# A change to a kernel

A Trainium2 kernel in Tile. Each change is traced through the code before it is run; then its result is given, and at the end why.

## The inputs

From the reference program:

~~~python
D_MODEL = 1024
BATCH = 1
SEQ = 2048
DEPTH = 1
DEC_BATCH = 8
DEC_SEQ = 4
PAST_LEN = 16384
PAGE_SIZE = 128
A_HEAD_DIM = 64
A_HEADS = D_MODEL // A_HEAD_DIM
A_WIDTH = A_HEADS * A_HEAD_DIM
A_DECAY_LORA = 64
A_ICL_LORA = 64
A_GN_EPS = 64e-5
B_HEADS = 4
B_QK_DIM = D_MODEL // 8
B_V_DIM = 2 * B_QK_DIM
B_QK_WIDTH = B_HEADS * B_QK_DIM
B_V_WIDTH = B_HEADS * B_V_DIM
RET_CHUNK = 128
ROPE_BASE = 10000.0
LN_EPS = 1e-5
SHIFT_WIDTH = 3 * A_WIDTH + A_DECAY_LORA + A_ICL_LORA
IN_SPLITS = (A_WIDTH, A_WIDTH, A_WIDTH, A_DECAY_LORA, A_ICL_LORA,
             A_WIDTH,
             B_QK_WIDTH, B_QK_WIDTH, B_V_WIDTH, B_V_WIDTH,
             D_MODEL, D_MODEL)
IN_WIDTH = sum(IN_SPLITS)
DEEPNORM_ALPHA = (2.0 * DEPTH) ** 0.25
DEEPNORM_BETA = (8.0 * DEPTH) ** -0.25
kernel_name = 'rwkv7_retention_gated_hybrid_step'
~~~

The reference program's inputs, by name, type and shape:

~~~text
x_prompt: float32 [1, 2048, 1024]
x_sample: float32 [8, 4, 1024]
c_prompt: float32 [1, 1024]
c_sample: float32 [8, 1024]
state_shift: float32 [1, 8, 3200]
state_wkv: float32 [1, 8, 16, 64, 64]
state_ret: float32 [1, 8, 4, 128, 256]
w_ada: float32 [1, 1024, 3072]
b_ada: float32 [1, 3072]
w_in: float32 [1, 1024, 9344]
mu_shift: float32 [1, 3200]
w0: float32 [1, 1024]
w_decay_up: float32 [1, 64, 1024]
a0: float32 [1, 1024]
w_icl_up: float32 [1, 64, 1024]
k_k: float32 [1, 1024]
k_a: float32 [1, 1024]
r_k: float32 [1, 16, 64]
gn_a_gain: float32 [1, 1024]
gn_a_bias: float32 [1, 1024]
w_out: float32 [1, 1024, 1024]
ln_gain: float32 [1, 1024]
ln_bias: float32 [1, 1024]
~~~

## The kernel

This version passes the check below. Parts that the changes do not touch are left out, as marked.

~~~python
import heapq
import math
from contextlib import ExitStack, contextmanager
import numpy as np
import concourse.bass as bass
import concourse.tile as tile
from concourse import mybir
F32 = mybir.dt.float32
F32R = mybir.dt.float32r
F16 = mybir.dt.float16
I32 = mybir.dt.int32
AF = mybir.ActivationFunctionType
# ... lines 13 to 16 left out
MUL, ADD, SUB, MAX = ALU.mult, ALU.add, ALU.subtract, ALU.max
D = 1024
NK = D // 128
SEG = 512
JT = 256
C = JT // 64
# ... lines 23 to 27 left out
ND = NDEC * TDEC
# ... lines 29 to 31 left out
ALPHA = 2.0 ** 0.25
LN_EPS = 1e-5
# ... lines 34 to 48 stand in the diff
WARM = 0
AH = (((0,0),(1,0)),((2,0),),((3,0),),((4,0),),((0,1),(1,1)),((2,1),),((3,1),),((4,1),))
RUN = 2
UPO = 700
JBN = 3, 2, 2, 2, 2
JB=dict(zip(("AR", "W", "UV", "BT", "Z"), JBN))
# ... lines 55 to 82 left out
    lev = []
# ... lines 84 to 98 left out
    sc = 128.0 ** -0.5
# ... lines 100 to 115 left out
    half = 64
# ... lines 117 to 123 left out
    cp, sp = table(np.arange(seq))
# ... lines 125 to 128 left out
def host_layout(x_prompt, x_sample, c_prompt, c_sample, state_shift, state_wkv, state_ret, w_ada, b_ada, w_in,
                mu_shift, w0, w_decay_up, a0, w_icl_up, k_k, k_a, r_k, gn_a_gain, gn_a_bias, w_out, ln_gain, ln_bias):
    ac = np.ascontiguousarray
    A = np.asarray
    seq = x_prompt.shape[1]
    ns = seq // SEG
# ... lines 135 to 137 left out
    xs = A(x_sample).transpose(1, 0, 2).reshape(ND, D)
# ... lines 139 to 144 left out
    keep = np.r_[0:5248, 6272:9344]
    wf = w[:, keep].reshape(2, 4, 128, 65, 128)
# ... lines 147 to 188 left out
_PSTRIDE = 1 << 24
# ... lines 190 to 207 left out
    def unsqueeze(self, i):
        return self._new(np.expand_dims(self.v, i), lambda a: a.unsqueeze(i))
    def broadcast_to(self, shape):
        return self._new(np.broadcast_to(self.v, shape), lambda a: a.broadcast_to(shape))
    def rearrange(self, pat, **kw):
        left, right = (self._terms(x) for x in pat.split("->"))
        size = dict(kw)
        for term, n in zip(left, self.v.shape):
            unknown = [x for x in term if x not in size]
            known = int(np.prod([size[x] for x in term if x in size]))
            for x in unknown:
                size[x] = n // known
        v = self.v.view()
        assert [x for t in left for x in t] == [x for t in right for x in t]
        v.shape = tuple(int(np.prod([size[x] for x in t])) for t in right)
        return self._new(v, lambda a: a.rearrange(pat, **kw))
# ... lines 224 to 246 left out
        p0, f0 = divmod(off, _PSTRIDE)
        p1, f1 = p0 + 1, f0 + 1
# ... lines 249 to 260 left out
        self.tag, self.shape, self.dt, self.name, self.whole = tag, shape, dt, name, whole
# ... lines 262 to 269 left out
        self.first = self.last = None
# ... lines 271 to 274 left out
class Tag:
    def __init__(self, pool, tag, bufs, psum):
        self.pool, self.tag, self.bufs, self.psum = pool, tag, bufs, psum
# ... lines 278 to 281 left out
    def prepare(self):
        ends, self.conc = [], []
        for i, t in enumerate(self.order):
# ... lines 285 to 287 left out
            heapq.heappush(ends, t.last.num)
            self.conc.append(len(ends))
        self.need = max(self.conc)
        assert self.need <= self.bufs, (self.pool.name, self.tag, self.need)
        self.conc = np.array(self.conc)
    def fits(self, t):
        if not self.free:
# ... lines 295 to 301 stand in the diff
        for i in ahead:
            if i > j:
                if n + int(self.conc[j:i].max()) > self.bufs:
# ... lines 305 to 321 left out
    def __init__(self, plan, name, bufs, space=None):
        self.plan, self.name, self.bufs, self.space = plan, name, bufs, space
        self.tags = {}
    def tile(self, shape, dt, tag=None, name=None, bufs=None):
        key = tag or name
        if key not in self.tags:
            self.tags[key] = Tag(self, key, bufs or self.bufs, self.space is PSUM)
        t = VTile(self.tags[key], list(shape), dt, name or key, self.space is PSUM)
        return t.view
class Op:
    __slots__ = ("bundle", "eng", "after", "fn", "succ", "npred", "ready", "new", "tiles", "prio", "sig", "num", "occ", "lat", "start", "name", "lab")
# ... lines 333 to 343 left out
class Plan:
# ... lines 345 to 352 left out
        self.reserve = ()
    @contextmanager
    def bundle(self):
        self.open = []
        yield
        if len(self.open) > 1:
            self.open[0].bundle = self.open[1:]
        self.open = None
    def pool(self, name, bufs, space=None):
        p = VPool(self, name, bufs, space)
        self.pools.append(p)
        return p
    def add(self, eng, method, a, kw):
        outs, ins = [], []
        for k, x in list(enumerate(a)) + list(kw.items()):
# ... lines 368 to 371 left out
            else:
                ins.append(x)
        op = Op()
        op.after = []
        op.bundle = ()
# ... lines 377 to 382 stand in the diff
            b = x.box()
            for q, c in x.t.writes:
# ... lines 385 to 446 left out
        self.reserve = ()
# ... lines 448 to 451 left out
    def cost(self, eng, method, a, kw, outs, ins):
# ... lines 453 to 459 left out
        if eng == "PE":
            r = kw["lhsT"] if "lhsT" in kw else kw["in_"]
            K, M = r.v.shape[0], int(np.prod(r.v.shape[1:]))
# ... lines 463 to 465 left out
        ps = any(x.t.whole for x in outs + ins)
# ... lines 467 to 494 left out
    def schedule(self):
# ... lines 496 to 522 left out
        while n < total:
# ... lines 524 to 606 left out
            for g in woken:
                if g.free and g.waiting:
                    w, g.waiting = sorted(g.waiting, key=lambda o: o.prio), []
# ... lines 610 to 624 left out
        first = av[0][0]
# ... lines 626 to 670 left out
        self.shape, self.at, self.dt = (part(K), part(M)), (r0, c0), dt
# ... lines 672 to 684 left out
        self.shape, self.free, self.start, self.last, self.used, self.passes = None, 0.0, 0.0, 0.0, [], 0
# ... lines 686 to 702 left out
        self.shape, self.start, self.last, self.free, self.used, self.passes = q.shape, st, q.stream, end, [q.at], q.passes
# ... lines 704 to 710 left out
class Mixer:
    def __init__(self, ctx, tc, i, o, seq, dseg):
        self.tc, self.i, self.o = tc, i, o
        pl = self.pl = Plan(tc, ctx)
        nc = self.nc = pl
        self.T, self.V, self.A, self.G = nc.tensor, nc.vector, nc.scalar, nc.gpsimd
        self.ns = seq // SEG
        self.dseg = dseg
        pool = pl.pool
        self.cp = pool("cp", 1)
        self.up = pool("up", 1)
        self.ww = pool("ww", NWB)
        self.t5p = pool("t5", NT5)
        self.fxp = pool("fx", NFX)
        self.t3p = pool("t3", NT3)
        self.t2p = pool("t2", NT2)
# ... lines 727 to 733 stand in the diff
        self.pp = pool("pp", NPP, space=PSUM)
        self.sm = pool("sm", NSM, space=PSUM)
        self.ch = pool("ch", 1, space=PSUM)
        self.yy = pool("yy", 1, space=PSUM)
        self.mg = {}
        self.begin = None
        self.first, self.early, self.turn = {}, {}, []
# ... lines 741 to 744 left out
    def t5(self, shape=(128, 512), dt=F32):
        return self.t5p.tile(list(shape), dt, tag="t5", name="t5")
    def fx(self, shape=(128, 512), dt=F32):
        return self.fxp.tile(list(shape), dt, tag="fx", name="fx")
# ... lines 749 to 761 stand in the diff
        cp, i, nc = self.cp, self.i, self.nc
        c1 = lambda shape, name, dt=F32: cp.tile(list(shape), dt, name=name)
        cT = c1((128, NK, 9), "cT")
        self.pl.queue = []
        nc.sync.dma_start(out=cT, in_=i["cT"])
        self.vec = c1((128, NVEC), "vec")
# ... lines 768 to 771 left out
        self.act(th, cT, AF.Tanh, scale=0.5)
        self.V.scalar_tensor_tensor(out=self.sct[:, :, 0:9], in0=th, scalar=1.0, in1=cT, op0=ADD, op1=MUL)
        self.V.tensor_scalar(out=self.sct[:, :, 0:9], in0=self.sct[:, :, 0:9], scalar1=0.5, scalar2=None, op0=MUL)
        self.ident = self.cc("id")
# ... lines 776 to 778 left out
        self.V.tensor_scalar(out=ba, in0=ba, scalar1=1.0, scalar2=None, op0=ADD)
# ... lines 780 to 787 left out
    def setup2(self):
        self.vdram = self.drp.tile([ND, D], F32, name="vdram")
        self.gdram = self.drp.tile([9, D], F32, name="gdram")
        cp, i, nc = self.cp, self.i, self.nc
        c1 = lambda shape, name, dt=F32: cp.tile(list(shape), dt, name=name)
        v = self.vv
        self.omu = c1((128, NSB), "omu")
        self.V.tensor_scalar(out=self.omu, in0=v("mu"), scalar1=-1.0, scalar2=1.0, op0=MUL, op1=ADD)
        self.hw0 = c1((128, 8), "hw0")
        self.V.tensor_scalar(out=self.hw0, in0=v("w0"), scalar1=0.5, scalar2=None, op0=MUL)
        self.ha0 = c1((128, 8), "ha0")
        self.V.tensor_scalar(out=self.ha0, in0=v("a0"), scalar1=0.5, scalar2=None, op0=MUL)
        self.hka = c1((128, 8), "hka")
        self.V.tensor_scalar(out=self.hka, in0=v("ka"), scalar1=0.5, scalar2=None, op0=MUL)
        self.oka = c1((128, 8), "oka")
        self.V.tensor_scalar(out=self.oka, in0=v("ka"), scalar1=-0.5, scalar2=1.0, op0=MUL, op1=ADD)
# ... lines 804 to 807 left out
        self.id16 = c1((128, 64), "id16", F16)
        self.V.tensor_copy(out=self.id16[0:64], in_=self.ident[0:64, 0:64])
        self.V.tensor_copy(out=self.id16[64:128], in_=self.ident[64:128, 64:128])
        self.bones = c1((128, 128), "bones", F32R)
        self.lev = c1((128, 6, 64), "lev", F16)
        lv = self.t5()
        nc.sync.dma_start(out=lv, in_=i["lev"])
# ... lines 815 to 823 stand in the diff
        self.lastp = c1((128, NSB), "lastp")
        self.sc = c1((128, NPAIR, HD), "sc")
        self.G.memset(self.sc, 0.0)
        self.sret = c1((128, NH_B, 256), "sret")
        self.G.memset(self.sret, 0.0)
# ... lines 829 to 831 left out
    def vv(self, name, n=None):
        o = VOFF[name]
        w = {"mu": NSB, "ba": 16, "sel": 9}.get(name, 8)
        return self.vec[:, o:o + w] if n is None else self.vec[:, o + n:o + n + 1]
# ... lines 836 to 841 left out
        ps = self.ps()[:, 0:256]
# ... lines 843 to 850 left out
        self.A.copy(out=a, in_=ps)
        ps = self.ps()[:, 0:18].rearrange("p (e n) -> p e n", e=2)
        for e in range(2):
            self.T.matmul(ps[:, e], lhsT=a[:, e * 128:(e + 1) * 128], rhs=self.vv("sel"), start=True, stop=True)
        self.V.tensor_tensor(out=self.ada[:, k::8, :], in0=ps,
                             in1=self.vv("ba")[:, k::8].unsqueeze(2).broadcast_to([128, 2, 9]), op=ADD)
# ... lines 857 to 876 left out
    def hilo(self, hi, lo, src, eng=None):
        self.A.copy(out=hi, in_=src)
        (eng or self.V).tensor_tensor(out=lo, in0=src, in1=hi.bitcast(F32), op=SUB)
# ... lines 880 to 921 left out
    def ahead(self, n, g):
        new = lambda tag: self.jb.tile([128, 512], F32R, tag=tag, name="w0", bufs=JB[tag])
        blk = FIRST[n]
        kw = {}
        if n == 2:
            t = self.jb.tile([128, 2, 512], F32R, tag="W", name="w0", bufs=JB["W"])
# ... lines 928 to 934 left out
                self.wfirst[n] = self.ww.tile([128, 2, 2, 512], F32R, tag="ww", name="ww")
            kw = dict(hi=self.wfirst[n][:, g, 0], lo=self.wfirst[n][:, g, 1])
        self.first[blk, g] = self.split(self.i["wf"][blk, g], **kw)
        if g == 0 and n > 2:
            self.early[blk] = (self.ch, self.yy)[n - 3].tile([128, 512], F32, tag=("ch", "yy")[n - 3], name="pp")
    def split(self, src, hi, lo, gate=None):
        raw = self.fx()
        self.nc.sync.dma_start(out=raw, in_=src)
        if gate is not None:
            g = self.t2()
            self.nc.sync.dma_start(out=g, in_=self.gdram[0:1, gate * 256:(gate + 1) * 256].broadcast_to([128, 256]))
            r = raw.rearrange("p (k c) -> p k c", k=2)
            self.G.tensor_tensor(out=r, in0=r, in1=g.unsqueeze(1).broadcast_to([128, 2, 256]), op=MUL)
# ... lines 948 to 957 stand in the diff
                self.split(src, w[:, g, 0], w[:, g, 1])
            if keep:
# ... lines 960 to 973 stand in the diff
                k = g * 4 + k4
                ks = slice(k4 * 128, (k4 + 1) * 128)
# ... lines 976 to 981 stand in the diff
                        self.pl.hold = None
        if dec:
            t = self.tiny(ND)
            for j in range(2):
                self.A.copy(out=t[:, j * 16:(j + 1) * 16], in_=pts[j][:, 256 - 256 * j:272 - 256 * j])
            self.nc.sync.dma_start(out=self.ddram[:, dst], in_=t)
# ... lines 988 to 1000 stand in the diff
        if s == self.ns - 1:
            p, c0, n = parts[-1]
            self.V.tensor_copy(out=self.lastp[:, b:b + 1], in_=p[:, n - 1:n])
        return y
    def lora_seg(self, s):
# ... lines 1006 to 1008 left out
        for w in range(2):
            L = self.j1.tile([128, 512], F32R, tag="lora%d" % w, name="lora")
# ... lines 1011 to 1014 left out
    def lora_weights(self, p):
        self.pl.hold = self.lwop
        raw = self.t2((128, 2, 128))
        self.nc.sync.dma_start(out=raw, in_=self.i["wl"][p, :, 0:2])
        self.pl.hold = None
        w = self.jb.tile([128, 4, 128], F32R, tag="lw", name="lw")
        self.A.copy(out=w[:, 0:2], in_=raw)
        self.G.tensor_tensor(out=w[:, 2:4], in0=raw, in1=w[:, 0:2].bitcast(F32), op=SUB)
        return w
    def lora_up(self, ps, w, which, cols):
        x = self.lora[which]
# ... lines 1026 to 1032 stand in the diff
        for (p, c0, n) in self.proj(s, gb, dg):
            t = self.t5()
            self.act(t[:, 0:n], p, AF.Tanh, scale=0.5)
            self.V.scalar_tensor_tensor(out=out[:, c0:c0 + n], in0=t[:, 0:n], scalar=1.0, in1=out[:, c0:c0 + n],
                                        op0=ADD, op1=MUL)
    def rstd(self, var, eps, n, P=128):
        V = self.V
# ... lines 1040 to 1045 left out
        self.G.tensor_tensor(out=y, in0=x, in1=self.mhalf[0:P, 0:n], op=ALU.pow)
# ... lines 1047 to 1049 left out
        self.T.matmul(ps, lhsT=self.bones, rhs=hi, start=True, stop=False)
        self.T.matmul(ps, lhsT=self.bones, rhs=lo, start=False, stop=True)
    def pair_inputs(self, s, p):
        lw = self.lora_weights(p)
# ... lines 1054 to 1056 left out
        sq = self.t5()
        self.act(sq, k, AF.Square, scale=self.vv("kk", p))
        ps = self.ps()
        self.headsum(ps, sq, self.t5(dt=F32R), self.t5(dt=F32R))
        self.V.tensor_scalar(out=sq, in0=ps, scalar1=1e-24, scalar2=None, op0=MAX)
# ... lines 1062 to 1074 stand in the diff
        r3, k3, v2, kn3 = c3(r[:, cs]), k[:, cs], v[:, cs], c3(kn[:, cs])
        ps = self.ps()
        th, ta = self.t2(), self.t2()
        with self.pl.bundle():
            self.pl.reserve = (th, ta)
# ... lines 1080 to 1085 left out
        G.tensor_scalar(out=sg[:, :, 1:65], in0=c3(th), scalar1=1.0, scalar2=1.0, op0=ADD, op1=MUL)
# ... lines 1087 to 1089 left out
        V.tensor_tensor_scan(out=cu.rearrange("p c t -> p (c t)"), data0=self.cc("scan"),
                             data1=sg.rearrange("p c t -> p (c t)"), initial=0.0, op0=MUL, op1=ADD)
        P = self.t2((128, C, 65))
        self.act(P, cu, AF.Exp, scale=-0.5 * CDEC)
        PL = self.jb.tile([128, C], F32, tag="PL", name="PL")
        G.tensor_copy(out=PL, in_=P[:, :, 64])
        Pi = self.t2()
        self.act(c3(Pi), cu[:, :, 1:65], AF.Exp, scale=0.5 * CDEC)
        AR = self.jb.tile([128, C, 128], F32, tag="AR", name="AR", bufs=JB["AR"])
        BK = self.j1.tile([128, C, 128], F32, tag="BK", name="BK")
        V.tensor_tensor(out=AR[:, :, 0:64], in0=kn3, in1=P[:, :, 0:64], op=MUL)
        V.tensor_tensor(out=AR[:, :, 64:128], in0=r3, in1=P[:, :, 1:65], op=MUL)
        kka = self.t2()
        V.scalar_tensor_tensor(out=c3(kka), in0=c3(ta), scalar=1.0, in1=kn3, op0=ADD, op1=MUL)
        km = self.t2()
        G.tensor_scalar(out=km, in0=ta, scalar1=self.hka[:, p:p + 1], scalar2=self.oka[:, p:p + 1], op0=MUL, op1=ADD)
        G.tensor_tensor(out=km, in0=km, in1=k3, op=MUL)
        for h in range(2):
            R = slice(h * 64, h * 64 + 64)
# ... lines 1109 to 1113 left out
        V.scalar_tensor_tensor(out=rk, in0=r[:, cs], scalar=self.vv("rk", p), in1=km, op0=MUL, op1=MUL)
        ps = self.ps()
        self.headsum(ps[:, 0:JT], rk, self.t2(dt=F32R), self.t2(dt=F32R))
        bv = self.jb.tile([128, JT], F32, tag="bv", name="bv")
        V.tensor_tensor(out=bv, in0=ps[:, 0:JT], in1=v2, op=MUL)
        UV = self.jb.tile([128, C, 2, 64], F32, tag="UV", name="UV", bufs=JB["UV"])
        ps = self.ps()
        pv = ps[:, 0:JT].rearrange("p (q t) -> p q t", q=2)
        self.pl.reserve = (UV,)
        for q in range(2):
            T.transpose(out=pv[:, q], in_=v2[:, q * 128:(q + 1) * 128], identity=self.ident)
        for e in range(2):
            for h in range(2):
                A.copy(out=UV[64 - h * 64:128 - h * 64, e::2, h, :], in_=pv[e * 64:e * 64 + 64, :, h * 64:h * 64 + 64])
        ps = self.ps().rearrange("p (c t) -> p c t", c=C)
        for c in range(C):
            T.transpose(out=ps[:, c], in_=BK[:, c], identity=self.ident)
        BT = self.jb.tile([128, C, 128], F32, tag="BT", name="BT", bufs=JB["BT"])
# ... lines 1132 to 1243 stand in the diff
        self.V.tensor_tensor(out=t, in0=t, in1=self.ob[p % 2][:, cs], op=ADD)
        mh, ml = self.mtile(p % 2)
        self.A.copy(out=mh[:, cs], in_=t)
        G.tensor_tensor(out=ml[:, cs], in0=t, in1=mh[:, cs].bitcast(F32), op=SUB)
    def decode(self):
        V, A, G, T, nc = self.V, self.A, self.G, self.T, self.nc
        HS = (slice(0, 64), slice(64, 128))
# ... lines 1251 to 1274 left out
        pl = [p8(self.ps()[:, 0:256]) for _ in range(2)]
# ... lines 1276 to 1288 left out
        V.tensor_scalar(out=P, in0=P, scalar1=1.0, scalar2=None, op0=ADD)
# ... lines 1290 to 1293 left out
        self.act(Pi, P, AF.Exp, scale=0.5 * CDEC)
        self.act(P, P, AF.Exp, scale=-0.5 * CDEC)
        k = mixed(8, 8)
        kn = d8()
        V.tensor_tensor(out=kn, in0=k, in1=vb("kk"), op=MUL)
        sq = d8()
        self.act(sq, kn, AF.Square)
        ps = p8(self.ps()[:, 0:256])
        T.matmul(ps, lhsT=self.bones.bitcast(F32), rhs=sq, start=True, stop=True)
        V.tensor_scalar(out=sq, in0=ps, scalar1=1e-24, scalar2=None, op0=MAX)
        self.act(sq, sq, AF.Ln, scale=2.0 ** 20)
# ... lines 1305 to 1477 left out
    def groupnorm(self, Y3, n):
        V = self.V
        st = self.tiny(24)
        mv = self.tiny(8)
        for c in range(n):
            V.bn_stats(out=st[:, c * 6:c * 6 + 6], in_=Y3[:, c])
            V.bn_aggr(out=mv[:, 2 * c:2 * c + 2], in_=st[:, c * 6:c * 6 + 6])
        rs = self.rstd(mv[:, 1:2 * n:2], GN_EPS, n)
        yc = self.t3((128, n, 64))
        V.tensor_tensor(out=yc, in0=Y3, in1=mv[:, 0:2 * n:2].unsqueeze(2).broadcast_to([128, n, 64]), op=SUB)
        V.tensor_tensor(out=yc, in0=yc, in1=rs.unsqueeze(2).broadcast_to([128, n, 64]), op=MUL)
        return yc
    def rotary(self, parts, out):
        V = self.V
        co, si = self.rope
        for p, c0, n in parts:
            cs = slice(c0, c0 + n)
            t = self.t5()
            V.tensor_tensor(out=out[:, cs], in0=p, in1=co[:, cs], op=MUL)
            V.tensor_tensor(out=t[64:128, 0:n], in0=p[0:64], in1=si[0:64, cs], op=MUL)
            V.tensor_tensor(out=t[0:64, 0:n], in0=p[64:128], in1=si[64:128, cs], op=MUL)
            V.tensor_tensor(out=out[:, cs], in0=out[:, cs], in1=t[:, 0:n], op=ADD)
    def ret_proj(self, s, h):
# ... lines 1501 to 1509 stand in the diff
        pdv = self.ps() if dec else None
        for gi in range(4):
            if gi % 2 == 0:
                wp = self.wpair("wv", (h, gi), [self.i["wv"][h, gi + g] for g in range(2)], s < self.ns - 1)
            hi, lo = wp[gi % 2]
            for k2 in range(2):
                kt = gi * 2 + k2
                ws = slice(k2 * 256, (k2 + 1) * 256)
                for qi, (w, u) in enumerate(((hi, self.uh), (hi, self.ul), (lo, self.uh))):
                    for i in range(4):
                        c0 = i * 128 + (ND if dec and i > 1 else 0)
# ... lines 1521 to 1536 left out
    def ret_math(self, s, h):
        V, A, G, T = self.V, self.A, self.G, self.T
# ... lines 1539 to 1585 left out
        for e in range(2):
            ps = self.ps()
            for c in range(4):
                T.transpose(out=ps[:, c * 128:(c + 1) * 128], in_=pe[c // 2][:, c % 2, e * 128:(e + 1) * 128],
                            identity=self.ident)
            V.scalar_tensor_tensor(out=self.ob[e], in0=ps, scalar=0.25, in1=self.ob[e], op0=MUL, op1=MUL)
    def outproj(self, s, h, dec):
        T, V, A, G = self.T, self.V, self.A, self.G
        last = s == self.ns - 1
# ... lines 1595 to 1598 left out
        for q in range(4):
# ... lines 1600 to 1604 left out
            else:
                if q % 2 == 0:
                    wp = self.wpair("wo", (h, q), [self.i["wo"][h, q + g] for g in range(2)], s < self.ns - 2)
                hi, lo = wp[q % 2]
            ws = [slice(k * 256, (k + 1) * 256) for k in range(2)]
            for i2 in range(2):
                pz = self.pp.tile([128, 2, 256], F32, tag="pp", name="pp")
# ... lines 1612 to 1618 stand in the diff
                            n += 1
                z = self.zt[:, 2 * i2:2 * i2 + 2, qs]
                if h == 0 and last:
                    x = self.fx((128, 2, 256))
                    r = s * SEG + i2 * 256
# ... lines 1624 to 1636 left out
    def outproj_last(self, s):
        T, V, A, G, nc = self.T, self.V, self.A, self.G, self.nc
        h = NH_B - 1
        ws = [slice(k * 256, (k + 1) * 256) for k in range(2)]
# ... lines 1641 to 1648 left out
        for q in range(4):
            t = [self.up.tile([128, SEG + ND], F32R, tag="u%s%d" % (c, q), name="wo")[:, 0:512] for c in "hl"]
            w.append(self.split(self.i["wo"][h, q], *t, gate=q))
        for i in range(4):
            if i % 2 == 0:
                st, mv = self.tiny(48), self.tiny(8)
            for f in range(2):
                pz = self.pp.tile([128, 2, 256], F32, tag="pp", name="pp")
# ... lines 1657 to 1663 stand in the diff
                            n += 1
                z = self.zt[:, i, hs[f]]
# ... lines 1666 to 1686 left out
    def outproj_dec(self, h, w):
        T, V, A = self.T, self.V, self.A
        ws = [slice(k * 256, (k + 1) * 256) for k in range(2)]
# ... lines 1690 to 1708 left out
    def final(self, zs, P, xin, xo, dec):
# ... lines 1710 to 1714 left out
        for q in range(2):
            gate = self.fx()
# ... lines 1717 to 1731 left out
        for q in range(2):
# ... lines 1733 to 1736 left out
            for i in range(n):
                z = zs[i][q]
                V.tensor_scalar(out=z, in0=z, scalar1=mv[:, 2 * i:2 * i + 1], scalar2=rs[:, i:i + 1], op0=SUB, op1=MUL)
                G.tensor_tensor(out=z, in0=z, in1=g[0:P], op=MUL)
                V.tensor_tensor(out=z, in0=z, in1=b[0:P], op=ADD)
                nc.sync.dma_start(out=xo[i][:, hs[q]], in_=z)
# ... lines 1743 to 1749 stand in the diff
            self.pl.prio_off = 0
            if s == 0:
# ... lines 1752 to 1754 left out
            od = s == self.dseg + 1
# ... lines 1756 to 1778 stand in the diff
                        self.ret_proj(s, h)
                    elif step[0] == "S":
                        self.ret_math(s, h)
                    elif step[0] == "O" and pend is not None:
                        self.outproj(*pend)
                        pend = None
                    elif step[0] == "A" and s == 0 and h == 0:
                        self.pl.hold = self.pl.ops[-1]
                        self.ada_gate()
# ... lines 1788 to 1794 stand in the diff
        nc.sync.dma_start(out=self.o["nrp"].rearrange("a p v -> p a v"), in_=self.sret)
        self.pl.emit()
def build(tc, ins, outs, seq, dseg):
    with ExitStack() as ctx:
        Mixer(ctx, tc, ins, outs, seq, dseg).run()
def kernel(**inputs):
# ... lines 1801 to 1805 left out
    ins = {n: nc.dram_tensor("in_" + n, a.shape, mybir.dt.from_np(a.dtype), kind="ExternalInput").ap()
           for n, a in lay.items()}
    outs = {n: nc.dram_tensor("out_" + n, sh, F32, kind="ExternalOutput").ap() for n, sh in out_shapes(seq)}
# ... lines 1809 to 1812 left out
~~~

## The check

Each version is built for the chip and then run in the instruction-level simulator with its race detector on. The run must end, and the outputs must be finite and agree with the reference within bounds. A version can fail by a data race, a semaphore race, a deadlock, NaN or inf, wrong values, a read of memory that it has not written, or a refusal by the build. The simulator fills memory that was never written with NaN and refuses most reads of bytes that still belong to an earlier tile. Tile gives a tile its slot at its first write; tiles of one tag take their slots in the order in which the code first writes them, while other ready work may be reordered; a deadlock over slots is found when the kernel is built.

## Change 1, to the kernel above

~~~diff
--- before.py
+++ after.py
@@ -34,15 +34,21 @@
 GN_EPS = 64e-5
 CDEC = math.exp(-0.5)
 LN2 = math.log(2.0)
-NWB, NFX, ND3, NT3, NT2, NT5 = 3, 4, 7, 2, 6, 11
+NWB, NFX, NT3, NT2, NT5 = 3, 4, 2, 10, 10
 STAY = 0.5
-WIN = 1000
+WIN = 500
 DWIN = 600
 SWITCH = 200
 AHEAD = 1000000
 NOB = 1
-ORDER = "G0 A D P0 R G1 S O M0 P1 M1"
-LAST = "P0 P1 R G0 G1 S O M0 M1"
+BEGIN = "G0 A P0 J R G1 S P1 N O J M00 M01 M10"
+ORDER = "P0 J R G0 D G1 S P1 N O J M00 M01 M10"
+LAST = "P0 J N P1 J E R G0 G1 S O M00 M01 M10 M11"
+INORD = 1
+LATE = ()
+EARLY = ()
+EVICT = 0
+NG = 3
 DL = 2.55
 FIRST = 24, 41, 57, 0, 8
 HU = 0
@@ -295,7 +301,7 @@
             return False
         if t.idx == self.next:
             return True
-        if self.tag == "ww":
+        if self.tag == "ww" and INORD:
             return False
         ahead = sorted([i for i in self.live if i > self.next] + [t.idx])
         j, n = self.next, len(ahead)
@@ -377,6 +383,8 @@
         op.eng, op.succ, op.npred, op.ready, op.new, op.tiles = eng, [], 0, 0.0, [], []
         op.num = len(self.ops)
         op.prio = op.num + self.prio_off
+        if eng in ("DVE", "ACT", "POOL") and any(x.t.whole for x in ins):
+            op.prio -= EVICT
         op.sig, op.occ, op.lat = self.cost(eng, method, a, kw, outs, ins)
         preds = {}
         for x in ins:
@@ -727,7 +735,6 @@
         self.jb = pool("jb", 2)
         self.j1 = pool("j1", 1)
         self.tn = pool("tn", 4)
-        self.d3p = pool("d3", ND3)
         self.drp = pool("drp", 1, space=DRAM)
         self.cache = {}
         self.wfirst = {}
@@ -749,13 +756,13 @@
     def t3(self, shape=(128, JT), dt=F32):
         return self.t3p.tile(list(shape), dt, tag="t3", name="t3")
     def d3(self, shape=(128, JT), dt=F32):
-        return self.d3p.tile(list(shape), dt, tag="d3", name="d3")
+        return self.t2p.tile(list(shape), dt, tag="t2", name="d3")
     def t2(self, shape=(128, JT), dt=F32):
         return self.t2p.tile(list(shape), dt, tag="t2", name="t2")
     def ps(self, shape=(128, 512)):
         return self.sm.tile(list(shape), F32, tag="sm", name="sm")
     def tiny(self, n=16, dt=F32):
-        return self.tn.tile([128, n], dt, tag="tn%d%s" % (n, "i" if dt == I32 else ""), name="tn", bufs={72: 1, 48: 2, 8: 2}.get(n, 4))
+        return self.tn.tile([128, n], dt, tag="tn%d%s" % (n, "i" if dt == I32 else ""), name="tn", bufs={72: 1, 48: 2, 8: 2, 128: 3}.get(n, 4))
     def act(self, out, in_, func, bias=0.0, scale=1.0):
         return self.A.activation(out, in_, func, bias=bias, scale=scale)
     def setup(self):
@@ -815,9 +822,9 @@
         self.V.tensor_copy(out=self.lev, in_=lv[:, 0:384].rearrange("p (l t) -> p l t", t=64))
         self.V.tensor_copy(out=self.bones, in_=lv[:, 384:512])
         self.bd = {}
-        for name, n in (("M", 1), ("L", 1), ("H", 2), ("Z", 2)):
-            self.bd[name] = [c1((128, C, 128), "bd%s%d" % (name, q), F16) for q in range(n)]
-            for t in self.bd[name]:
+        for name in "MLHZ":
+            self.bd[name] = c1((128, 2 * C, 128), "bd" + name, F16)
+            for t in (self.bd[name],):
                 self.G.memset(t, 0.0)
         self.carry = c1((128, NSB), "carry")
         self.G.memset(self.carry, 0.0)
@@ -948,10 +955,12 @@
         self.A.copy(out=hi, in_=raw)
         self.G.tensor_tensor(out=lo, in0=raw, in1=hi.bitcast(F32), op=SUB)
         return hi, lo
-    def wpair(self, name, ix, srcs, keep=True):
+    def wpair(self, name, ix, srcs, keep=True, to=None):
         key = (name,) + ix
         w = self.ww.tile([128, 2, 2, 512], F32R, tag="ww", name="ww")
         if key in self.cache:
+            if to is not None:
+                self.pl.reserve = (to,)
             self.G.dma_start(out=w, in_=self.cache[key])
         else:
             for g, src in enumerate(srcs):
@@ -960,14 +969,15 @@
                 self.cache[key] = self.drp.tile([128, 2, 2, 512], F32, name="wc_" + "_".join(map(str, key)))
                 self.nc.sync.dma_start(out=self.cache[key], in_=w.bitcast(F32))
         return [(w[:, g, 0], w[:, g, 1]) for g in range(2)]
-    def proj(self, s, blk, dst):
+    def proj(self, s, blk, dst, to=None):
         dec = s == self.dseg
         n = 2 if dec else 1
         pts = [self.early.pop(blk, None) or self.pp.tile([128, 512], F32, tag="pp", name="pp") for _ in range(n)]
         if (blk, 0) in self.first:
             ws = [self.first.pop((blk, g)) for g in range(2)]
         else:
-            ws = self.wpair("wf", (blk,), [self.i["wf"][blk, g] for g in range(2)], s < self.ns - 1)
+            ws = self.wpair("wf", (blk,), [self.i["wf"][blk, g] for g in range(2)], s < self.ns - 1,
+                            to if to is not None and to.t.tag.tag in EARLY else None)
         for g in range(2):
             hi, lo = ws[g]
             for k4 in range(4):
@@ -976,6 +986,8 @@
                 for q, (w, u) in enumerate(((hi, self.uh), (hi, self.ul), (lo, self.uh))):
                     for j in range(n):
                         mv = u[k][:, j * 272:(j + 1) * 272] if dec else u[k][:, 0:512]
+                        if to is not None and to.t.tag.tag in LATE and to.t.first is None and k == q == j == 0 and not (s == 0 and blk in FIRST):
+                            self.pl.reserve = (to,)
                         self.pl.hold = self.begin if s == 0 and k == 0 and blk in FIRST else None
                         self.T.matmul(pts[j][:, 0:272] if dec else pts[j], lhsT=w[:, ks], rhs=mv,
                                       start=(k == 0 and q == 0), stop=(k == 7 and q == 2))
@@ -988,13 +1000,13 @@
             return [(pts[0][:, 0:256], 0, 256), (pts[1][:, 16:272], 256, 256)]
         return [(pts[0], 0, 512)]
     def proj_mix(self, s, b, y=None):
-        parts = self.proj(s, b, b)
+        y = self.t5() if y is None else y
+        parts = self.proj(s, b, b, y if y.t.first is None else None)
         t = self.t5((128, 516))
         for p, c0, n in parts:
             self.act(t[:, 1 + c0:1 + c0 + n], p, AF.Copy, scale=self.vv("mu", b))
         self.G.tensor_copy(out=t[:, 0:1], in_=self.carry[:, b:b + 1])
         self.G.tensor_copy(out=self.carry[:, b:b + 1], in_=t[:, 512:513])
-        y = self.t5() if y is None else y
         for p, c0, n in parts:
             self.V.scalar_tensor_tensor(out=y[:, c0:c0 + n], in0=p, scalar=self.omu[:, b:b + 1], in1=t[:, c0:c0 + n],
                                         op0=MUL, op1=ADD)
@@ -1026,7 +1038,7 @@
         self.T.matmul(ps, lhsT=w[:, which], rhs=x[:, cols], start=True, stop=False)
         self.T.matmul(ps, lhsT=w[:, 2 + which], rhs=x[:, cols], start=False, stop=True)
     def silu_gate(self, s, zb, gb, dz, dg, out):
-        for (p, c0, n) in self.proj(s, zb, dz):
+        for (p, c0, n) in self.proj(s, zb, dz, out):
             t = self.t5()
             self.act(t[:, 0:n], p, AF.Tanh, scale=0.5)
             self.V.scalar_tensor_tensor(out=out[:, c0:c0 + n], in0=t[:, 0:n], scalar=1.0, in1=p, op0=ADD, op1=MUL)
@@ -1062,13 +1074,10 @@
         self.act(sq, sq, AF.Ln, scale=2.0 ** 20)
         self.act(sq, sq, AF.Exp, bias=self.b10, scale=-0.5)
         self.V.scalar_tensor_tensor(out=sq, in0=k, scalar=self.vv("kk", p), in1=sq, op0=MUL, op1=MUL)
-        g = self.jb.tile([128, 512], F32, tag="gate", name="gate_t")
+        g = self.jb.tile([128, 512], F32, tag="gate", name="gate_t", bufs=NG)
         self.silu_gate(s, 25 + p, 49 + p, 25 + p, 49 + p, g)
         return r, k, v, sq, g, lw
-    def diag(self, name):
-        self.bd[name].append(self.bd[name].pop(0))
-        return self.bd[name][-1]
-    def job(self, s, p, j, r, k, v, kn, g, lw):
+    def prep(self, s, p, j, q, r, k, v, kn, g, lw):
         V, A, G, T = self.V, self.A, self.G, self.T
         cs = slice(j * JT, (j + 1) * JT)
         c3 = lambda a: a.rearrange("p (c t) -> p c t", c=C)
@@ -1132,112 +1141,141 @@
         A.copy(out=BT, in_=ps)
         W = self.jb.tile([128, 2, C, 128], F32, tag="W", name="W", bufs=JB["W"])
         ma = self.cc("ma").unsqueeze(1).broadcast_to([128, C, 128])
-        B16 = self.j1.tile([128, C, 64], F16, tag="B16", name="B16")
         HS = (slice(0, 64), slice(64, 128))
-        Bl, MB = self.diag("L"), self.diag("M")
         pw = [self.ps().rearrange("p (c t) -> p c t", c=C) for _ in range(2)]
         with self.pl.bundle():
             for c in range(C):
                 for h in range(2):
                     T.matmul(pw[h][:, c], lhsT=BK[HS[h], c], rhs=AR[HS[h], c], start=True, stop=True)
+        B16, Bl, D = self.B16, self.bd["L"], slice(q * C, (q + 1) * C)
         for h in range(2):
             R = HS[h]
             V.tensor_tensor(out=W[:, h], in0=pw[h], in1=ma, op=MUL)
-            self.A.copy(out=B16[R], in_=W[R, h, :, 0:64])
-            G.tensor_tensor(out=Bl[R, :, R], in0=W[R, h, :, 0:64], in1=B16[R], op=SUB)
+            self.A.copy(out=B16[R, D], in_=W[R, h, :, 0:64])
+            G.tensor_tensor(out=Bl[R, D, R], in0=W[R, h, :, 0:64], in1=B16[R, D], op=SUB)
             self.A.copy(out=W[R, h, :, 0:64], in_=AR[R, :, 0:64])
-        i16 = self.id16.unsqueeze(1).broadcast_to([128, C, 64])
-        M16 = self.j1.tile([128, C, 64], F16, tag="M16", name="M16")
+        self.turns.append((p, AR, W, UV, BT, PL, bv, g[:, cs]))
+    def half(self, s, p, j, ins):
+        if not self.turns:
+            self.B16 = self.j1.tile([128, 2 * C, 64], F16, tag="B16", name="B16")
+        self.prep(s, p, j, len(self.turns), *ins)
+    def solve(self):
+        V, A, G, T = self.V, self.A, self.G, self.T
+        HS = (slice(0, 64), slice(64, 128))
+        ps_, self.turns = self.turns, []
+        Q = range(len(ps_))
+        N = len(Q) * C
+        B16, Bl, MB = self.B16[:, 0:N], self.bd["L"], self.bd["M"]
+        i16 = self.id16.unsqueeze(1).broadcast_to([128, N, 64])
+        M16 = B16
         V.tensor_tensor(out=M16, in0=B16, in1=i16, op=ADD)
-        zx = lambda: self.jb.tile([128, 2, C, 64], F16, tag="ZX", name="ZX")
-        hh = lambda: self.jb.tile([128, C, 64], F16, tag="HH", name="HH")
-        lv = lambda l: self.lev[:, l].unsqueeze(1).broadcast_to([128, C, 64])
+        ZX = self.j1.tile([128, 2, 2 * C, 64], F16, tag="ZX", name="ZX")[:, :, 0:N]
+        H = self.j1.tile([128, 2 * C, 64], F16, tag="HH", name="HH")[:, 0:N]
+        lv = lambda l: self.lev[:, l].unsqueeze(1).broadcast_to([128, N, 64])
+        pn = lambda: self.ps().rearrange("p (c t) -> p c t", c=2 * C)[:, 0:N]
         def blocks(name, x):
-            d = self.diag(name)
+            t = self.bd[name][:, 0:N]
             for R in HS:
-                V.tensor_copy(out=d[R, :, R], in_=x[R])
-            return d
+                V.tensor_copy(out=t[R, :, R], in_=x[R])
+            return t
         def prod(ps, lhs, rhs):
             with self.pl.bundle():
-                for c in range(C):
+                for c in range(N):
                     T.matmul(ps[:, c], lhsT=lhs[:, c], rhs=self.id16 if rhs is None else rhs[:, c], start=True, stop=True)
-        ZX = zx()
         V.tensor_tensor(out=ZX[:, 0], in0=M16, in1=lv(0), op=MUL)
         ZB = blocks("Z", ZX[:, 0])
         for R in HS:
-            V.tensor_copy(out=MB[R, :, R], in_=M16[R])
-        ps = self.ps()
-        prod(c3(ps[:, 0:JT]), ZB, None)
-        self.A.copy(out=ZX[:, 1], in_=c3(ps[:, 0:JT]))
+            V.tensor_copy(out=MB[R, 0:N, R], in_=M16[R])
+        ps = pn()
+        prod(ps, ZB, None)
+        A.copy(out=ZX[:, 1], in_=ps)
         for l in range(1, 6):
-            ps = self.ps()
-            prod(c3(ps[:, 0:JT]), MB, ZX[:, 1])
-            H = hh()
-            V.tensor_tensor(out=H, in0=c3(ps[:, 0:JT]), in1=lv(l), op=MUL)
-            ps = self.ps().rearrange("p (z c t) -> p z c t", z=2, c=C)
-            prod(ps[:, 1], ZB, H)
-            prod(ps[:, 0], blocks("H", H), ZX[:, 0])
-            ZX = zx()
-            self.A.copy(out=ZX, in_=ps)
+            ps = pn()
+            prod(ps, MB, ZX[:, 1])
+            V.tensor_tensor(out=H, in0=ps, in1=lv(l), op=MUL)
+            p0, p1 = pn(), pn()
+            prod(p1, ZB, H)
+            prod(p0, blocks("H", H), ZX[:, 0])
+            A.copy(out=ZX[:, 1], in_=p1)
+            A.copy(out=ZX[:, 0], in_=p0)
             if l < 5:
                 ZB = blocks("Z", ZX[:, 0])
-        ps = self.ps()
-        pr = c3(ps[:, 0:JT])
+        ps = pn()
+        with self.pl.bundle():
+            for c in range(N):
+                T.matmul(ps[:, c], lhsT=MB[:, c], rhs=ZX[:, 1, c], start=True, stop=False)
+                T.matmul(ps[:, c], lhsT=Bl[:, c], rhs=ZX[:, 1, c], start=False, stop=True)
+        V.scalar_tensor_tensor(out=H, in0=ps, scalar=-1.0, in1=i16, op0=MUL, op1=ADD)
+        ps = pn()
+        prod(ps, blocks("H", H), ZX[:, 0])
+        Z = self.j1.tile([128, 2 * C, 64], F32, tag="Z", name="Z")[:, 0:N]
+        V.tensor_tensor(out=Z, in0=ps, in1=ZX[:, 0], op=ADD)
+        Y = self.yy.tile([128, 512], F32, tag="yy", name="yy").rearrange("p (c t) -> p c t", c=2 * C)
+        for q in Q:
+            for h in range(2):
+                A.copy(out=ps_[q][3][HS[h], 0, h], in_=self.sc[HS[h], ps_[q][0]])
         for c in range(C):
-            T.matmul(pr[:, c], lhsT=MB[:, c], rhs=ZX[:, 1, c], start=True, stop=False)
-            T.matmul(pr[:, c], lhsT=Bl[:, c], rhs=ZX[:, 1, c], start=False, stop=True)
-        H = hh()
-        V.scalar_tensor_tensor(out=H, in0=pr, scalar=-1.0, in1=i16, op0=MUL, op1=ADD)
-        ps = self.ps()
-        prod(c3(ps[:, 0:JT]), blocks("H", H), ZX[:, 0])
-        Z = self.jb.tile([128, C, 64], F32, tag="Z", name="Z", bufs=JB["Z"])
-        V.tensor_tensor(out=Z, in0=c3(ps[:, 0:JT]), in1=ZX[:, 0], op=ADD)
-        Y = self.yy.tile([128, 512], F32, tag="yy", name="yy")
-        Y3 = c3(Y[:, 0:JT])
-        for h in range(2):
-            self.A.copy(out=UV[HS[h], 0, h], in_=self.sc[HS[h], p])
-        for c in range(C):
-            cp = self.ch.tile([128, 512], F32, tag="ch", name="ch")
-            X, U, S = (cp[:, q * 64:(q + 1) * 64] for q in range(3))
+            cp = self.ch.tile([128, 512], F32, tag="ch", name="ch").rearrange("p (k q t) -> p k q t", k=4, q=2)
+            X, U, S = (cp[:, i, 0:len(Q)] for i in range(3))
             with self.pl.bundle():
-                for h in range(2):
-                    T.matmul(X[HS[h]], lhsT=W[:, h, c, 0:64], rhs=UV[:, c, h], start=True, stop=True)
-            xs = self.tiny(64)
-            self.A.copy(out=xs, in_=X)
-            pst = self.tiny(64)
-            for h in range(2):
-                R = HS[h]
-                self.act(pst[R], UV[R, c, h], AF.Copy, scale=PL[R, c:c + 1])
-            with self.pl.bundle():
-                for h in range(2):
-                    T.matmul(U[HS[h]], lhsT=Z[HS[h], c], rhs=xs[HS[h]], start=True, stop=True)
-                for h in range(2):
-                    T.matmul(Y3[HS[h], c], lhsT=AR[HS[h], c, 64:128], rhs=UV[HS[h], c, h], start=True, stop=False)
-            self.act(UV[HS[0], c, 0], U[HS[0]], AF.Copy, scale=-1.0)
-            V.tensor_scalar(out=UV[HS[1], c, 1], in0=U[HS[1]], scalar1=-1.0, scalar2=None, op0=MUL)
-            with self.pl.bundle():
-                for h in range(2):
-                    T.matmul(S[HS[h]], lhsT=BT[:, c, HS[h]], rhs=UV[:, c, h], start=True, stop=True)
-                for h in range(2):
-                    T.matmul(Y3[HS[h], c], lhsT=W[:, h, c, 64:128], rhs=UV[:, c, h], start=False, stop=True)
-            if c < C - 1:
+                for q in Q:
+                    p, AR, W, UV, BT, PL = ps_[q][:6]
+                    for h in range(2):
+                        T.matmul(X[HS[h], q], lhsT=W[:, h, c, 0:64], rhs=UV[:, c, h], start=True, stop=True)
+            xs = self.tiny(128).rearrange("p (q t) -> p q t", q=2)[:, 0:len(Q)]
+            A.copy(out=xs, in_=X)
+            pst = self.tiny(128).rearrange("p (q t) -> p q t", q=2)
+            for q in Q:
+                p, AR, W, UV, BT, PL = ps_[q][:6]
                 for h in range(2):
                     R = HS[h]
-                    V.scalar_tensor_tensor(out=UV[R, c + 1, h], in0=S[R], scalar=PL[R, c:c + 1], in1=pst[R],
+                    self.act(pst[R, q], UV[R, c, h], AF.Copy, scale=PL[R, c:c + 1])
+            with self.pl.bundle():
+                for q in Q:
+                    for h in range(2):
+                        T.matmul(U[HS[h], q], lhsT=Z[HS[h], q * C + c], rhs=xs[HS[h], q], start=True, stop=True)
+                for q in Q:
+                    p, AR, W, UV, BT, PL = ps_[q][:6]
+                    for h in range(2):
+                        T.matmul(Y[HS[h], q * C + c], lhsT=AR[HS[h], c, 64:128], rhs=UV[HS[h], c, h], start=True, stop=False)
+            for q in Q:
+                UV = ps_[q][3]
+                self.act(UV[HS[0], c, 0], U[HS[0], q], AF.Copy, scale=-1.0)
+                V.tensor_scalar(out=UV[HS[1], c, 1], in0=U[HS[1], q], scalar1=-1.0, scalar2=None, op0=MUL)
+            with self.pl.bundle():
+                for q in Q:
+                    p, AR, W, UV, BT, PL = ps_[q][:6]
+                    for h in range(2):
+                        T.matmul(S[HS[h], q], lhsT=BT[:, c, HS[h]], rhs=UV[:, c, h], start=True, stop=True)
+                for q in Q:
+                    p, AR, W, UV, BT, PL = ps_[q][:6]
+                    for h in range(2):
+                        T.matmul(Y[HS[h], q * C + c], lhsT=W[:, h, c, 64:128], rhs=UV[:, c, h], start=False, stop=True)
+            for q in Q:
+                p, AR, W, UV, BT, PL = ps_[q][:6]
+                if c < C - 1:
+                    for h in range(2):
+                        R = HS[h]
+                        V.scalar_tensor_tensor(out=UV[R, c + 1, h], in0=S[R, q], scalar=PL[R, c:c + 1], in1=pst[R, q],
+                                               op0=MUL, op1=ADD)
+                else:
+                    V.scalar_tensor_tensor(out=self.sc[:, p], in0=S[:, q], scalar=PL[:, c:c + 1], in1=pst[:, q],
                                            op0=MUL, op1=ADD)
-            else:
-                V.scalar_tensor_tensor(out=self.sc[:, p], in0=S, scalar=PL[:, c:c + 1], in1=pst, op0=MUL, op1=ADD)
-        yn = self.groupnorm(Y3, C)
-        ps = self.yy.tile([128, 512], F32, tag="yy", name="po")[:, 0:JT].rearrange("p (q t) -> p q t", q=2)
-        for q in range(2):
-            T.transpose(out=ps[:, q], in_=yn[:, 2 * q:2 * q + 2].rearrange("p c t -> p (c t)"), identity=self.ident)
-        t = self.t3()
-        for e in range(2):
-            for R in HS:
-                A.copy(out=c3(t)[R, e::2], in_=ps[HS[e], :, R])
-        V.tensor_scalar(out=t, in0=t, scalar1=self.vv("gg", p), scalar2=self.vv("gb", p), op0=MUL, op1=ADD)
-        V.tensor_tensor(out=t, in0=t, in1=bv, op=ADD)
-        V.scalar_tensor_tensor(out=g[:, cs], in0=t, scalar=0.25, in1=g[:, cs], op0=MUL, op1=MUL)
+        yn = [self.groupnorm(Y[:, q * C:(q + 1) * C], C) for q in Q]
+        po = self.yy.tile([128, 512], F32, tag="yy", name="po").rearrange("p (q e t) -> p q e t", q=2, e=2)
+        for q in Q:
+            with self.pl.bundle():
+                for e in range(2):
+                    T.transpose(out=po[:, q, e], in_=yn[q][:, 2 * e:2 * e + 2].rearrange("p c t -> p (c t)"), identity=self.ident)
+        for q in Q:
+            p, bv, g = ps_[q][0], *ps_[q][6:]
+            t = self.t3()
+            for e in range(2):
+                for R in HS:
+                    A.copy(out=t.rearrange("p (c t) -> p c t", c=C)[R, e::2], in_=po[HS[e], q, :, R])
+            V.tensor_scalar(out=t, in0=t, scalar1=self.vv("gg", p), scalar2=self.vv("gb", p), op0=MUL, op1=ADD)
+            V.tensor_tensor(out=t, in0=t, in1=bv, op=ADD)
+            V.scalar_tensor_tensor(out=g, in0=t, scalar=0.25, in1=g, op0=MUL, op1=MUL)
     def merge(self, p, j, g):
         cs = slice(j * JT, (j + 1) * JT)
         A, G, t = self.A, self.G, g[:, cs]
@@ -1501,9 +1539,9 @@
         V, A, G, T = self.V, self.A, self.G, self.T
         dec = s == self.dseg
         q = self.t5()
-        self.rotary(self.proj(s, 33 + h, 33 + h), q)
+        self.rotary(self.proj(s, 33 + h, 33 + h, q), q)
         k = self.t5()
-        parts = self.proj(s, 37 + h, 37 + h)
+        parts = self.proj(s, 37 + h, 37 + h, k)
         self.rotary(parts, k)
         vt = self.j1.tile([128, 4, 256], F32, tag="vt", name="vt")
         pv = [self.pp.tile([128, 2, 256], F32, tag="pp", name="pp") for _ in range(2)]
@@ -1612,7 +1650,7 @@
                 for j in range(2):
                     i = i2 * 2 + j
                     n = 0
-                    for k in range(2):
+                    for k in (1, 0):
                         mh, ml = self.mg[k]
                         for w, m in ((hi, mh), (hi, ml), (lo, mh)):
                             T.matmul(pz[:, j], lhsT=m[:, i * 128:(i + 1) * 128], rhs=w[:, ws[k]], start=n == 0, stop=n == 5)
@@ -1657,7 +1695,7 @@
                 for j in range(2):
                     hi, lo = w[2 * f + j]
                     n = 0
-                    for k in range(2):
+                    for k in (1, 0):
                         mh, ml = self.mg[k]
                         for a, m in ((hi, mh), (hi, ml), (lo, mh)):
                             T.matmul(pz[:, j], lhsT=m[:, i * 128:(i + 1) * 128], rhs=a[:, ws[k]], start=n == 0, stop=n == 5)
@@ -1743,7 +1781,7 @@
     def run(self):
         nc = self.nc
         pend = None
-        self.ob = {}
+        self.ob, self.turns = {}, []
         for s in range(self.ns):
             self.pl.prio_off = -UPO if s else 0
             self.uprep(s)
@@ -1756,23 +1794,22 @@
             for h in range(NH_B):
                 last = s == self.ns - 1 and h == NH_B - 1
                 gate = {}
-                for step in (LAST if last else ORDER).split():
+                for step in (LAST if last else ORDER if s + h else BEGIN).split():
                     x = int(step[1:] or 0)
                     if step[0] == "P":
                         p = 2 * h + x
                         ins = self.pair_inputs(s, p)
                         gate[x] = ins[4]
-                        if "J" in ORDER:
-                            jj = ins
-                        else:
-                            for j in range(SEG // JT):
-                                self.job(s, p, j, *ins)
                     elif step[0] == "J":
-                        for j in range(SEG // JT):
-                            self.job(s, 2 * h + x, j, *jj)
+                        self.half(s, p, 0, ins)
+                        self.solve()
+                        self.half(s, p, 1, ins)
+                    elif step[0] == "E":
+                        self.solve()
+                    elif step[0] == "N" and pend is not None:
+                        self.merge(2 * pend[1] + 1, 1, late)
                     elif step[0] == "M":
-                        for j in range(SEG // JT):
-                            self.merge(2 * h + x, j, gate[x])
+                        self.merge(2 * h + x // 10, x % 10, gate[x // 10])
                     elif step[0] == "G":
                         self.ret_gate(s, h, x)
                     elif step[0] == "R":
@@ -1788,7 +1825,7 @@
                         self.pl.hold = None
                     elif step[0] == "D" and s == self.dseg + 1 and h == 0:
                         self.decode()
-                pend = (s, h, od)
+                pend, late = (s, h, od), gate[1]
         self.outproj(*pend)
         nc.sync.dma_start(out=self.o["nsp"], in_=self.lastp)
         nc.sync.dma_start(out=self.o["nwp"].rearrange("a p v -> p a v"), in_=self.sc)
~~~

### Trace

1. The hunks in order.
 - Constants: NT2 6→10, NT5 11→10, ND3 gone, new order strings, INORD=1, EVICT=0, EARLY and LATE empty, NG=3.
 - `fits`: "ww" stays in order while INORD is set.
 - `add`: `op.prio -= EVICT`.
 - Pools: d3 moves into tag t2; tiny(128) gets 3 bufs.
 - `bd`: one tile of 2·C blocks per letter.
 - `wpair`, `proj`, `proj_mix`, `silu_gate`, `ret_proj`: a `to` argument.
 - Gate bufs 2→3.
 - `job` is split into `prep`, `half` and `solve`. B16 doubles its width, and ZX, HH and Z move to j1 at double width. One PSUM tile each for X/U/S ("ch") and for Y ("yy") now serves two jobs.
 - `outproj` loops run k = 1, 0.
 - `run`: steps J, E, N and Mxy, plus `late`.

2. Constants, `fits` and `add`. With `INORD = 1` the "ww" test is as before. With `EVICT = 0` priorities do not move. `LATE = ()` and `EARLY = ()` make both new `self.pl.reserve = (to,)` lines unreachable, since `to` becomes None in `wpair` and the tag test in `proj` is false. In `proj_mix`, `y` is now created before `proj`, but its slot still comes at its first write. These hunks close.

3. Space, per partition.
 - d3 frees 7·1024 = 7168 and t5 frees about 2064.
 - t2 adds 4·1040 = 4160 and the gate adds 2048.
 - `bd` goes from 6·1024 to 4·2048, adding 2048.
 - B16 adds 512 and M16's 512 goes. ZX, HH and Z keep their totals (2048, 1024, 2048).
 - tiny goes from 4·256 to 3·512, adding 512.
 - The net is a few hundred bytes less, before padding. Growth is not a concern. Whether decode fits 10 t2 slots rests on omitted lines.

4. The job sequence. In BEGIN, the first J has `turns` empty, so B16 is allocated, `prep` runs with q=0 for (p0,j0), and `solve` runs with N=4. Then `half(s,p,1)` makes (p0,j1) q=0. At P1 J, (p1,j0) gets q=1 and writes B16 and Bl at blocks 4..7. `solve` takes both with N=8, then (p1,j1) becomes q=0. In the next head, J solves (p1,j1) with (p2,j0). At the last head E solves the lone (p7,j1). Every block that `solve` reads was written in `prep`, and the diagonal tiles were memset. Off-diagonal quarters stay zero because only `[R, D, R]` is written. `M16 = B16` is in place, after Bl took its difference from B16, so it closes.

5. State order and slots. Each two-job `solve` holds two different p, and j0 of a p is solved before its j1, so `self.sc[:, p]` is carried correctly. Two live W, UV and BT fit JB = 2, because the next half is traced after `solve`. Gates: `late`, gate0 and gate1 make three, which is NG. No slot cycle shows in printed lines.

6. Operands. X, U and S occupy cp[k,q]: 3·128 fp32 columns in one bank. Y holds 8·64 = 512 columns, exactly 2 KiB. `xs` has [128, len(Q), 64] on both sides. `po` is 512 columns. VectorE's `S[:, q]` is the only PSUM input of its instruction. All are legal.

7. Y's accumulation groups in a two-job `solve`, c=0. Does each group survive until its second matmul? The first part runs `for q in Q` / `for h in range(2)`: `T.matmul(Y[HS[h], q * C + c], lhsT=AR..., start=True, stop=False)`. For q=0, h=0 the output is partitions 0–63, block 0; for q=1, h=0 it is partitions 0–63, block 4. Both lie in the one "yy" bank and the same quadrants. The later bundle then issues `T.matmul(Y[HS[h], q * C + c], lhsT=W[:, h, c, 64:128], ..., start=False, stop=True)` for q=0 and q=1.

8. The Trainium skill's PSUM page states that a `first_mm` matmul clears the written-bits of its whole 2 KiB bank on the quadrants it writes, data kept, and that a matmul without it overwrites where the bit is clear. So q=1's start clears block 0's bits while q=0's group is open. q=0's stop matmul then overwrites its AR·UV part instead of adding. q=1's bits were set last for block 4, so its stop matmul adds properly. The removed code opened only one group per quadrant: h=0 on partitions 0–63, h=1 on 64–127, closed before the next c.

9. Could another line save block 0? No memset of Y and no altered start flag appears. The order is TensorE program order inside the bundle, and the stop bundle needs UV, which waits on U. A middle trip c=1 repeats it with blocks 1 and 5, and the last, c=3, with blocks 3 and 7. Blocks 0..3 of every two-job `solve` lose the state-read term. The values stay finite, and groupnorm rescales a wrong vector. The correction product in `solve` (MB then Bl per c) pairs start and stop back to back, so it is sound.

10. N in ORDER: "P0 J R G0 D G1 S P1 N O J ...". Which `ob` does the late merge read? `merge(2*pend[1]+1, 1, late)` adds `self.ob[p % 2][:, cs]`, so ob[1]. By then S of the current head has run `out=self.ob[e]` for e = 0, 1 from that head's retention. For s=0, h=1 the late merge is pair 1 of head 0, columns 256..511, yet it takes head 1's ob[1]. `ret_gate`'s body is left out, but `ret_math`'s printed write alone makes the value head 1's. In LAST, N precedes G0, G1 and S, so there it is right. This is a second wrong value.

11. Remaining places. The k = (1, 0) loops still count n from 0 to 5, so start and stop fall on the ends. `pst` is read only at written q. Apart from row tiles, which in the printed lines write different quadrants or different banks, dependencies on tiles are Tile's to order, so no race follows from the printed lines.

12. Weighing. Two faults stand on every schedule: the interleaved groups of Y in one bank, met in the first two-job `solve`, and the late merge with the next head's `ob[1]`. Neither produces NaN, an unwritten read or a wait cycle. A build refusal over t2 or "sm" counts cannot be formed from the print and ranks lower. The forecast is finite, wrong outputs.

Verdict before the run: it gives wrong values (chance of passing: 3 in 100).

### Result

The version read memory that it had not written, or went out of bounds.

~~~text
RuntimeError: Attempt to read data for sbuf tensor B16_1021 (id: 193) accessed memory that's uninitialized
~~~

## Trying a fix

The message names a `B16` tile that is read before it is written. `prep` takes the block number as `q`, but its loop `for q in range(2):` around `T.transpose(out=pv[:, q], ...)` rebinds `q` to 1. `D = slice(q * C, (q + 1) * C)` comes later, so it is always blocks 4 to 7. The first `solve` has one turn, so N = 4, and `V.tensor_tensor(out=M16, in0=B16, ...)` reads blocks 0 to 3, which nobody wrote. The change set this off by adding the parameter `q`. The slice has to be taken from the caller's value, so it is taken on entry, ahead of every loop, left-out ones included. Behind it stand the faults of steps 8 and 10, mended too: only `q == 0` starts Y, and N precedes G1.

~~~diff
--- before.py
+++ after.py
@@ -43,5 +43,5 @@
 NOB = 1
 BEGIN = "G0 A P0 J R G1 S P1 N O J M00 M01 M10"
-ORDER = "P0 J R G0 D G1 S P1 N O J M00 M01 M10"
+ORDER = "P0 J N R G0 D G1 S P1 O J M00 M01 M10"
 LAST = "P0 J N P1 J E R G0 G1 S O M00 M01 M10 M11"
 INORD = 1
@@ -1079,4 +1079,5 @@
         return r, k, v, sq, g, lw
     def prep(self, s, p, j, q, r, k, v, kn, g, lw):
+        turn = slice(q * C, (q + 1) * C)
         V, A, G, T = self.V, self.A, self.G, self.T
         cs = slice(j * JT, (j + 1) * JT)
@@ -1148,5 +1149,5 @@
                 for h in range(2):
                     T.matmul(pw[h][:, c], lhsT=BK[HS[h], c], rhs=AR[HS[h], c], start=True, stop=True)
-        B16, Bl, D = self.B16, self.bd["L"], slice(q * C, (q + 1) * C)
+        B16, Bl, D = self.B16, self.bd["L"], turn
         for h in range(2):
             R = HS[h]
@@ -1238,5 +1239,5 @@
                     p, AR, W, UV, BT, PL = ps_[q][:6]
                     for h in range(2):
-                        T.matmul(Y[HS[h], q * C + c], lhsT=AR[HS[h], c, 64:128], rhs=UV[HS[h], c, h], start=True, stop=False)
+                        T.matmul(Y[HS[h], q * C + c], lhsT=AR[HS[h], c, 64:128], rhs=UV[HS[h], c, h], start=q == 0, stop=False)
             for q in Q:
                 UV = ps_[q][3]
~~~

Turn 0 now fills blocks 0 to 3 and turn 1 blocks 4 to 7, exactly what `solve` reads from `B16` and `Bl`. In Y, the start at q = 0 clears the bits of the bank in that quadrant, so q = 1 overwrites its own block and both later products add. N after J has its job solved and the old `ob[1]`. No space is added. The risk left is a slot or value fault in omitted lines, decode above all. Chance of passing: 72 in 100.

The patched version stopped with an error in the simulator.

~~~text
RuntimeError: I-2567: start=False matmul into yy_2526 outside an open accumulation group in that PSUM bank (none started, already stopped, or the data belongs to another group): missing start=True?
~~~

### A second try, on top of the first

The first fault is gone: `B16` no longer appears. The new message comes from the first try's own Y edit, which fell short. It refuses a start=False matmul into yy_2526 outside an open group of its bank. With `start=q == 0`, the AR product for q = 1 goes to block 4 + c, which no start has opened. `start=True` there returns the clash of step 8. So each group of Y has to open and close before the next opens. The AR product cannot simply move down, because `self.act(UV[HS[0], c, 0], ...)` and its V twin overwrite the state that it reads. A copy of that state in a third `tiny(128)` tile lets AR and W stand back to back inside the last bundle, as MB and Bl do.

~~~diff
--- before.py
+++ after.py
@@ -1226,4 +1226,5 @@
             xs = self.tiny(128).rearrange("p (q t) -> p q t", q=2)[:, 0:len(Q)]
             A.copy(out=xs, in_=X)
+            old = self.tiny(128).rearrange("p (q t) -> p q t", q=2)
             pst = self.tiny(128).rearrange("p (q t) -> p q t", q=2)
             for q in Q:
@@ -1231,4 +1232,5 @@
                 for h in range(2):
                     R = HS[h]
+                    A.copy(out=old[R, q], in_=UV[R, c, h])
                     self.act(pst[R, q], UV[R, c, h], AF.Copy, scale=PL[R, c:c + 1])
             with self.pl.bundle():
@@ -1236,8 +1238,4 @@
                     for h in range(2):
                         T.matmul(U[HS[h], q], lhsT=Z[HS[h], q * C + c], rhs=xs[HS[h], q], start=True, stop=True)
-                for q in Q:
-                    p, AR, W, UV, BT, PL = ps_[q][:6]
-                    for h in range(2):
-                        T.matmul(Y[HS[h], q * C + c], lhsT=AR[HS[h], c, 64:128], rhs=UV[HS[h], c, h], start=q == 0, stop=False)
             for q in Q:
                 UV = ps_[q][3]
@@ -1252,4 +1250,5 @@
                     p, AR, W, UV, BT, PL = ps_[q][:6]
                     for h in range(2):
+                        T.matmul(Y[HS[h], q * C + c], lhsT=AR[HS[h], c, 64:128], rhs=old[HS[h], q], start=True, stop=False)
                         T.matmul(Y[HS[h], q * C + c], lhsT=W[:, h, c, 64:128], rhs=UV[:, c, h], start=False, stop=True)
             for q in Q:
~~~

Every Y block now gets its start and its stop as neighbours in one bundle, so no other start in the bank falls between them, and finished blocks keep their data. `xs`, `old` and `pst` make three live tiles against three bufs, and `xs` is free after U, so the next trip finds a slot; no space is added. Y is now first written in the S bundle, as a later member, as it was in the U bundle. What remains is a fault in left-out lines. Chance of passing: 77 in 100.

The patched version passed the check.

The pass (simulator, no chip) confirms block placement and Y together; it tests no hunk alone. "which no start has opened" misreads the refusal: q = 0's start had opened the bank's group, and its `stop=True` closed it before q = 1's W product. So closing each group first is one cure; a single stop on the last q is another. The patch cures but adds copies and delays AR behind S. Moving N guesses at left-out `ob` lines.

## Why change 1 failed

A Python loop variable outlives its loop, so a parameter of that name is lost to every later line. This is Python scoping, read from the code. The old `job` had no parameter `q`, and nothing in it used the leftover value.

A chip would be harmed too (not run): in a two-job `solve` the second job overwrites the first one's blocks.

For Y, the Trainium skill's PSUM page gives the rule of step 8. The simulator further wants each of Y's start=False products inside a group still open in its bank. The old `Y3` held one job, so no second job's start or stop fell in between.

The trace in hindsight. Step 4 went wrong: "`prep` runs with q=0 for (p0,j0)" and "Every block that `solve` reads was written in `prep`". It assumed that the argument still held at `D = slice(q * C, (q + 1) * C)`, without following the name through the body that the diff keeps.

Step 12's forecast of finite, wrong outputs falls with it: the faults it weighed make no unwritten read, but the one that step 4 missed does. Steps 7 to 9 rest on the skill's rule and name a second fault that would be met later. No run reached that code with its starts unchanged; the patched version puts start and stop back to back, so it does not have it.

Step 10 rests on printed lines: `ret_math` writes `self.ob[e]` in S, and `merge` reads `self.ob[p % 2]` in N after it. The patched version moves N, so its pass does not show that the old place of N was wrong. The byte counts of step 3 recount correctly, to 464 bytes less.

To carry over. When a change adds a parameter to a function whose old body is kept, look in the whole body for a loop or other assignment that rebinds that name before the parameter is used.
